# A change to a kernel

A Trainium2 kernel in raw Bass. Each change is traced through the code before it is run; then its result is given, and at the end why.

## The inputs

From the reference program:

~~~python
D_MODEL = 1024
BATCH = 1
SEQ = 256
DEPTH = 2
HEAD_DIM = 64
EPS = 1e-6
A_HEADS = 8
A_PATTERNS = ((128, 1), (512, 4), (2048, 16))
B_Q_HEADS = 8
B_KV_HEADS = 2
B_GROUP = B_Q_HEADS // B_KV_HEADS
B_WINDOW = 128
ATTN_BLOCK = 128
ROPE_THETA = 500000.0
ROT_DIM = HEAD_DIM // 4
C_HEADS = 8
C_KEY_DIM = D_MODEL // C_HEADS
C_VAL_DIM = D_MODEL // C_HEADS
C_CHUNK = 64
D_FF = (7 * D_MODEL) // 2
N_EXPERTS = 8
TOP_K = 2
MOE_BLOCK = 128
N_EVEN = (DEPTH + 1) // 2
N_ODD = DEPTH // 2
A_WIDTH = A_HEADS * HEAD_DIM
B_Q_WIDTH = B_Q_HEADS * HEAD_DIM
B_KV_WIDTH = B_KV_HEADS * HEAD_DIM
IN_ATTN = 3 * A_WIDTH + B_Q_WIDTH + 2 * B_KV_WIDTH
MIX_ATTN = A_WIDTH + B_Q_WIDTH
C_K_WIDTH = C_HEADS * C_KEY_DIM
C_V_WIDTH = C_HEADS * C_VAL_DIM
IN_REC = 2 * C_K_WIDTH + 2 * C_V_WIDTH
kernel_name = "hybrid_dilated_swa_hgrn2_moe"
~~~

The reference program's inputs, by name, type and shape:

~~~text
x: float32 [1, 256, 1024]
positions: int32 [1, 256]
g_mix: float32 [2, 1024]
g_ffn: float32 [2, 1024]
g_final: float32 [1024]
w_in_attn: float32 [1, 1024, 2304]
w_out_attn: float32 [1, 1024, 1024]
attn_sinks: float32 [1, 8]
w_in_rec: float32 [1, 1024, 4096]
rec_lower_bounds: float32 [2, 1024]
rec_norm_g: float32 [1, 1024]
w_out_rec: float32 [1, 1024, 1024]
w_gate_dense: float32 [1, 1024, 3584]
w_up_dense: float32 [1, 1024, 3584]
w_down_dense: float32 [1, 3584, 1024]
w_router: float32 [1, 1024, 8]
w_gate_moe: float32 [1, 8, 1024, 3584]
w_up_moe: float32 [1, 8, 1024, 3584]
w_down_moe: float32 [1, 8, 3584, 1024]
~~~

## The kernel

This version passes the check below. Parts that the changes do not touch are left out, as marked.

~~~python
from contextlib import ExitStack
import numpy as np
import concourse.bass as bass
from concourse import mybir
ALU = mybir.AluOpType
ACT = mybir.ActivationFunctionType
AX = mybir.AxisListType
F32 = mybir.dt.float32
F32R = mybir.dt.float32r
I32 = mybir.dt.int32
U32 = mybir.dt.uint32
U8 = mybir.dt.uint8
P = 128
TT = 2
TOK = P * TT
D = 1024
# ... lines 17 to 19 left out
AH, BH, KVH = 8, 8, 2
# ... lines 21 to 23 left out
CH = 8
# ... lines 25 to 28 left out
BLK = 512
RAW = 7
SPL = 3
FB = FF // BLK
FCH = FF // P
FFN_UNITS = 4 * FB + FCH // 2
LEAD = RAW + SPL
AHEAD = 3
LEVELS = 7
BIG = 3.0e38
# ... lines 39 to 45 stand in the diff
FILLER = {0: (6, 0), 1: (6, 1), 2: (7, 0), 3: (7, 1), 4: (8, 0), 5: (8, 1),
# ... lines 47 to 53 stand in the diff
    def at(self, key, less=0):
        c = self.count.get(key, 0) - less
        p = self.per.get(key, 0)
        return c if self.var is None or not p else self.var * p + c
# ... lines 58 to 67 left out
def spread(ap, dim, n):
    shape = list(ap.shape)
    assert shape[dim] == 1
    shape[dim] = n
    return ap.broadcast_to(shape)
def col_blocks(w, c0, n):
    v = w.rearrange("(k p) f -> p k f", p=P)
    return [v[:, h * 4:h * 4 + 4, c0:c0 + n] for h in range(2)]
def build(nc, x, positions, g_mix, g_ffn, g_final, w_in_attn, w_out_attn, attn_sinks, w_in_rec,
# ... lines 77 to 79 left out
    with ctx:
        def sb(name, shape, dt=F32):
            return ctx.enter_context(nc.sbuf_tensor(name, shape, dt))
        def sem(name):
            return ctx.enter_context(nc.semaphore(name))
# ... lines 85 to 87 left out
        X = sb("X", [P, TT, D])
        U = sb("U", [P, TT, D])
        t_hi = sb("t_hi", [P, KC, TOK], F32R)
        t_lo = sb("t_lo", [P, KC, TOK], F32R)
        h_hi = sb("h_hi", [P, 2, BLK], F32R)
        h_lo = sb("h_lo", [P, 2, BLK], F32R)
        work = sb("work", [P, 13312])
        ident = sb("ident", [P, P])
        tri = sb("tri", [P, P])
        ones = sb("ones", [P, P])
        slots = sb("slots", [P, P])
        iota8 = sb("iota8", [P, 8])
        lev_mask = sb("lev_mask", [P, LEVELS, P], U8)
# ... lines 101 to 103 left out
        posi = sb("posi", [P, TT], I32)
        posf = sb("posf", [P, TT])
        rope = sb("rope", [P, 8, TT, 8])
# ... lines 107 to 113 stand in the diff
        wr_hi, wr_lo = wr16[:, :, 0:NE], wr16[:, :, NE:2 * NE]
        ST = sb("ST", [P, TOK])
        lgT = sb("lgT", [2 * NE, TOK])
# ... lines 117 to 130 left out
        bank = [ctx.enter_context(nc.psum_tensor(f"bank{i}", [P, BLK], F32)) for i in range(8)]
# ... lines 132 to 144 left out
        qT = w_at(0, 2048)
        kT = w_at(2048, 2048)
        fT = w_at(4096, 2048)
        aT = w_at(8192, 2048)
        aX = w_at(10240, 1024)
        V = w_at(11264, 2048).rearrange("p (t n) -> p t n", t=TT)
        sq = w_at(0, 2048).rearrange("p (s n) -> p s n", s=4)
# ... lines 152 to 166 left out
        def proj_place(nb, t, src):
            first = (0, AH, 28, 2 * AH, 2 * AH + BH)[nb]
# ... lines 169 to 178 left out
        unit_done = sem("unit_done")
        full = [sem(f"full{i}") for i in range(8)]
        free = [sem(f"free{i}") for i in range(8)]
# ... lines 182 to 193 left out
        roped = sem("roped")
        mx_ready, ex_ready = sem("mx_ready"), sem("ex_ready")
        p_ready, pv_done, oh_done = sem("p_ready"), sem("pv_done"), sem("oh_done")
# ... lines 197 to 203 stand in the diff
        hh_done = sem("hh_done")
        wr_hi_d, wr_split = sem("wr_hi_d"), sem("wr_split")
        rt_d, rt_e = sem("rt_d"), sem("rt_e")
# ... lines 207 to 215 left out
        stream = []
        for nb in range(4):
            stream += col_blocks(wa, nb * BLK, BLK)
        stream += [wa.rearrange("(k p) f -> p k f", p=P)[:, :, 4 * BLK:4 * BLK + 256]]
        out_a = [col_blocks(w_out_attn[0], nb * BLK, BLK) for nb in range(2)]
        stream += [out_a[nb][h] for h in range(2) for nb in range(2)]
        for b in range(FB):
            stream += col_blocks(w_gate_dense[0], b * BLK, BLK) + col_blocks(w_up_dense[0], b * BLK, BLK)
        down = w_down_dense[0].rearrange("(u k p) n -> p u k n", p=P, k=2)
        stream += [down[:, u] for u in range(FCH // 2)]
        narrow = wrr.rearrange("(k p) f -> p k f", p=P)
        for first in (D, 0):
            stream += [narrow[:, :, first + 256 * j:first + 256 * j + 256] for j in range(4)]
# ... lines 229 to 236 stand in the diff
        FULLS = {GATE + 1: 1, UP + 1: 1, TR: 4, TR + 1: 3}
        ROUND = dict([(f"fill{b}", c) for b, c in FILLS.items()] + [(f"full{b}", c) for b, c in FULLS.items()],
# ... lines 239 to 245 stand in the diff
        def _(sp):
            n = Tally()
            xv = x[0].rearrange("(t p) d -> p t d", p=P)
            sp.dma_start(X[:, 0, :], xv[:, 0, :]).then_inc(x_in, 16)
            sp.dma_start(rows[0:16, :], g_mix.rearrange("l (k p) -> (l k) p", p=P)).then_inc(small_in, 16)
            sp.dma_start(rows[16:32, :], g_ffn.rearrange("l (k p) -> (l k) p", p=P)).then_inc(small_in, 16)
            sp.dma_start(X[:, 1, :], xv[:, 1, :]).then_inc(x_in, 16)
            sp.dma_start(rows[32:40, :], rec_norm_g.rearrange("l (k p) -> (l k) p", p=P)).then_inc(small_in, 16)
            sp.dma_start(rows[40:56, :], rec_lower_bounds.rearrange("l (k p) -> (l k) p", p=P)).then_inc(small_in, 16)
            def load(src, k):
                seen = n.step("unit")
                if k >= RAW:
                    sp.wait_ge(lo_done, n.at("unit", RAW))
# ... lines 259 to 268 left out
            uv = w_up_moe[0].rearrange("e (k p) f -> p e k f", p=P)
# ... lines 270 to 295 left out
        def _(pool):
            pool.memset(ident[:], 0.0).then_inc(pool_seq, 1)
            pool.memset(tri[:], 1.0).then_inc(pool_seq, 1)
            pool.memset(ones[:], 1.0).then_inc(consts, 1)
            pool.memset(epsc[:, 0:1], EPS).then_inc(consts, 1)
            pool.memset(epsc[:, 1:2], float(np.pi / 2)).then_inc(consts, 1)
# ... lines 302 to 315 left out
            pool.wait_ge(unit_done, 20)
# ... lines 317 to 324 left out
            for hf in range(2):
                pool.wait_ge(fg_done, 4 * (hf + 1))
                for lev in range(1, LEVELS):
                    w = 1024 >> (lev - 1)
                    below = tot[lev - 1][:, hf * w:(hf + 1) * w].rearrange("p (n two) -> p n two", two=2)
                    if lev > 1:
# ... lines 331 to 341 stand in the diff
                    pool.tensor_tensor(kv[:, :, 0, :], kv[:, :, 0, :], spread(tv[:, :, 1, :], 2, half),
                                       ALU.mult).then_inc(kr_done, 1)
            pool.wait_ge(rows_set, 1)
            pool.wait_ge(u_done, TT)
            pool.wait_ge(y_stored, 16)
            for t in range(TT):
                for r in range(2):
                    pool.indirect_dma_start(out=sent, out_offset=bass.IndirectOffsetOnAxis(ap=row_to[:, t, r:r + 1], axis=0),
                                            in_=U[:, t, :], in_offset=None).then_inc(rows_sent, 16)
# ... lines 351 to 355 left out
            with pool.Fori(0, before) as i:
                pool.wait_ge(unit_done, i * FFN_UNITS + (U0 + 4 * FB + 1 - FFN_UNITS))
                pool.dma_start(xrow, sent_v[:, bass.ds(i + 1, 1), :]).then_inc(row_block, 16)
                pool.wait_ge(free[YB], i + Y_FREED[0] + 1)
                pool.wait_ge(free[YB + 1], i + Y_FREED[1] + 1)
                pool.dma_start(done_v[:, bass.ds(i, 1), :], ybuf).then_inc(y_stored, 16)
            pool.wait_ge(unit_done, before * FFN_UNITS + (U0 + 4 * FB + 1 - FFN_UNITS))
# ... lines 363 to 372 left out
        def _(act):
            n = Tally()
            def link(ins):
                ins.then_inc(act_seq, 1)
                act.wait_ge(act_seq, n.step("seq"))
            def wait_full(b):
                n.step(f"fill{b}")
                act.wait_ge(full[b], n.step(f"full{b}"))
            def wait_units(k, *banks):
                saw_product(*banks)
                act.wait_ge(unit_done, unit_at(k))
            def unit_at(k):
                return k if n.var is None else n.var * FFN_UNITS + k
            def saw_product(*banks):
                for b in banks:
                    n.step(f"fill{b}")
            def drained(*banks):
                for b in banks:
                    act.wait_ge(free[b], n.at(f"fill{b}"))
            def saw(*banks):
                for b in banks:
                    n.step(f"fill{b}")
                    n.step(f"full{b}")
            def split_to(k):
                while n.count.get("u", 0) < k:
                    u = n.count["u"] = n.count.get("u", 0) + 1
                    n.step("unit")
                    r = (u - 1) % RAW
                    act.wait_ge(loaded[r], n.step(f"loaded{r}", 16))
                    if u > SPL:
                        act.wait_ge(unit_done, n.at("unit", SPL))
                    act.activation(w_hi[:, (u - 1) % SPL, :], raw[:, r, :], ACT.Copy).then_inc(hi_done, 1)
# ... lines 405 to 408 left out
            act.dma_start(wr[:], w_router[0].rearrange("(k p) e -> p k e", p=P)).then_inc(wr_in, 16)
            def rms(k):
                for t in range(TT):
# ... lines 412 to 419 stand in the diff
                    for c in range(2):
                        k = 2 * j + c
                        act.activation(t_hi[:, k, :], bank[TB[j]][:, c * TOK:(c + 1) * TOK], ACT.Copy,
                                       scale=col[:, gain + k:gain + k + 1]).then_inc(th_done, 1)
            saw(4)
            act.wait_ge(consts, 12)
            act.activation(epsc[:, 3:4], epsc[:, 0:1], ACT.Copy)
            act.wait_ge(free[4], 1)
            t_hi_part(0, first=0)
            split_to(SPL)
# ... lines 430 to 435 left out
            act.activation(rope[:, 6, :, :], rope[:, 4, :, :], ACT.Sin, scale=-1.0,
                           bias=epsc[:, 1:2]).then_inc(rope_s, 1)
            act.wait_ge(wr_in, 16)
            act.activation(wr_hi, wr[:], ACT.Copy).then_inc(wr_hi_d, 1)
            def place(nb, b):
                to, src = proj_place(nb, 0, bank[b])
                act.activation(to, src, ACT.Copy, scale=ss[:, 0, 4:5]).then_inc(free[b], 1)
# ... lines 443 to 463 left out
            for s in range(AH + BH + 3):
# ... lines 465 to 480 left out
                if s < AH + BH:
# ... lines 482 to 484 left out
                    act.activation(sc[:, k, 0:P], sc[:, k, 0:P], ACT.Exp, scale=SCALE,
                                   bias=att[:, k, 2:3], accum_out=att[:, k, 4:5]).then_inc(ex_ready, 1)
                    act.activation(sc[:, k, P:3 * P], sc[:, k, P:3 * P], ACT.Exp, scale=SCALE,
                                   bias=att[:, k, 3:4], accum_out=att[:, k, 5:6]).then_inc(ex_ready, 1)
                    if g:
                        act.activation(att[:, k, 8:10], att[:, k, 10:12], ACT.Exp,
                                       scale=SCALE).then_inc(ex_ready, 1)
# ... lines 492 to 495 left out
                if s == 6:
                    wait_units(9, 3)
                    for t in range(TT):
                        to, src = proj_place(4, t, bank[3][:, t * 256:(t + 1) * 256])
                        ins = act.activation(to, src, ACT.Copy, scale=ss[:, 0, 4 + t:5 + t])
                    ins.then_inc(free[3], 1)
                if s in SPLIT_AT:
                    split_to(SPLIT_AT[s])
            def out_proj(base, banks):
                split_to(base + 4)
                saw_product(*banks[0], *banks[1])
            def next_stage(k, gain, base, x_banks):
# ... lines 508 to 511 left out
                drained(*x_banks)
# ... lines 513 to 516 left out
            def ffn_dense(base):
                for b in range(FB):
                    split_to(base + 4 * b + 5)
                    wait_units(base + 4 * b + 2, GATE, GATE + 1)
                    for t in range(TT):
                        act.activation(H[:, t, b * BLK:(b + 1) * BLK], bank[GATE + t][:], ACT.Silu,
                                       scale=ss[:, 1, 4 + t:5 + t]).then_inc(free[GATE + t], 1)
# ... lines 524 to 531 left out
                saw_product(GATE, GATE + 1, YB, YB + 1)
# ... lines 533 to 537 left out
            saw(7)
            for j in range(4):
                split_to(55 + j + 1 + SPL)
                saw_product(j)
                drained(j)
                act.activation(fT[:, j * BLK:(j + 1) * BLK], fT[:, j * BLK:(j + 1) * BLK],
                               ACT.Sigmoid).then_inc(sg_done, 1)
            for j in range(4):
                split_to(59 + j + 1 + SPL)
                saw_product(4 + j)
# ... lines 548 to 577 stand in the diff
            act.dma_start(gf[:], g_final.rearrange("(o n) -> o n", o=1).broadcast_to([P, D])).then_inc(gf_in, 16)
            saw(5, 4, 5)
            act.wait_ge(rt_d, 1)
            act.activation(rt[:, 5, :, 0:1], rt[:, 4, :, 0:1], ACT.Exp).then_inc(rt_e, 1)
            def gather_hi():
                for m, b in enumerate((GATE + 1, UP + 1)):
                    wait_full(b)
                    for c in range(4):
                        k = 4 * m + c
                        act.activation(t_hi[:, k, 0:CAP], bank[b][:, c * P:(c + 1) * P], ACT.Copy,
                                       scale=col[:, 24 + k:25 + k]).then_inc(th_done, 1)
# ... lines 589 to 593 left out
            assert (n.count[f"fill{YB}"], n.count[f"fill{YB + 1}"]) == Y_FREED
            nr = act.value_load(nrounds[0:1, 0:1], min_val=NE, max_val=2 * NE)
            with act.Fori(0, nr) as i:
# ... lines 597 to 614 left out
                act.activation(ybuf[:, 0:BLK], bank[YB][:], ACT.Copy).then_inc(free[YB], 1)
# ... lines 616 to 618 left out
            for t in range(TT):
                saw(*LAST[t])
                drained(*LAST[t])
                link(act.activation(U[:, t, :], X[:, t, :], ACT.Square, accum_out=ss[:, 4, t:t + 1]))
                act.activation(ss[:, 4, 2 + t:3 + t], ss[:, 4, t:t + 1], ACT.Sqrt, scale=1.0 / D,
                               bias=epsc[:, 0:1]).then_inc(sq_done, 1)
        @block.vector
        def _(dve):
            n = Tally()
            def link(ins):
                ins.then_inc(dve_seq, 1)
                dve.wait_ge(dve_seq, n.step("seq"))
            def wait_full(b):
                n.step(f"fill{b}")
                dve.wait_ge(full[b], n.step(f"full{b}"))
            def wait_units(k, *banks):
                saw_product(*banks)
                dve.wait_ge(unit_done, unit_at(k))
            def unit_at(k):
                return k if n.var is None else n.var * FFN_UNITS + k
            def saw_product(*banks):
                for b in banks:
                    n.step(f"fill{b}")
            def drained(*banks):
                for b in banks:
                    dve.wait_ge(free[b], n.at(f"fill{b}"))
            def saw(*banks):
                for b in banks:
                    n.step(f"fill{b}")
                    n.step(f"full{b}")
            def split_to(k):
                while n.count.get("u", 0) < k:
                    u = n.count["u"] = n.count.get("u", 0) + 1
                    dve.wait_ge(hi_done, n.step("unit"))
                    s, r = (u - 1) % SPL, (u - 1) % RAW
                    dve.tensor_tensor(w_lo[:, s, :], raw[:, r, :], w_hi[:, s, :].bitcast(F32),
                                      ALU.subtract).then_inc(lo_done, 1)
            def inverse_rms(k):
# ... lines 657 to 664 stand in the diff
                    dve.wait_ge(th_done, n.step("th", 2))
                    for c in range(2):
                        k = 2 * j + c
                        ins = dve.scalar_tensor_tensor(
                            t_lo[:, k, :], bank[TB[j]][:, c * TOK:(c + 1) * TOK], col[:, gain + k:gain + k + 1],
                            t_hi[:, k, :].bitcast(F32), ALU.mult, ALU.subtract)
                        if c == 1:
                            ins.then_inc(free[TB[j]], 1)
# ... lines 673 to 686 left out
            dve.wait_ge(full[4], 1)
# ... lines 688 to 767 left out
            drained(0, 1, 2, 3)
# ... lines 769 to 780 left out
            for s in range(AH + BH + 3):
# ... lines 782 to 786 left out
                if s < AH + BH:
                    k, g = s % 3, s >= AH
                    if s >= 3:
                        dve.wait_ge(full[PB], n.at(f"full{PB}"))
                    wait_full(SB[s % 2])
                    bias, b = biasB if g else biasA, SB[s % 2]
# ... lines 793 to 795 left out
                    dve.tensor_tensor_reduce(out=sc[:, k, P:3 * P], in0=bank[b][:, P:3 * P], in1=bias[:, P:3 * P],
                                             scale=1.0, scalar=-BIG, op0=ALU.add, op1=ALU.max,
# ... lines 798 to 800 left out
                    drained(b)
# ... lines 802 to 831 left out
                if s == 6:
                    saw_product(3)
                    drained(3, 6, 7)
# ... lines 835 to 837 left out
            def out_proj(base, banks, last):
                split_to(base + 4)
                for nb in range(2):
                    wait_units(base + last[nb] + 1, *banks[nb])
                    for t in range(TT):
                        add_to_x(t, nb, banks[nb][t])
                    if nb == 0:
                        split_to(base + 4 + 2)
# ... lines 846 to 857 left out
            def h_block(b, t, up_bank, gate_bank, rs=None):
                drained(gate_bank)
# ... lines 860 to 897 left out
            drained(7)
# ... lines 899 to 904 left out
            for j in range(4):
# ... lines 906 to 908 left out
                for c in range(2):
                    hd = 2 * j + c
                    fc = fT[:, hd * TOK:(hd + 1) * TOK]
                    link(dve.tensor_scalar(fc, fc, lbc[:, 6, hd:hd + 1], lbc[:, 5, hd:hd + 1], ALU.mult, ALU.add))
                    dve.tensor_scalar(kT[:, hd * TOK:(hd + 1) * TOK], fc, -1.0, 1.0, ALU.mult,
                                      ALU.add).then_inc(fg_done, 1)
            for j in range(4):
                split_to(59 + j + 1 + SPL)
                scale_rows(qT, 59, j, 4 + j)
                dve.wait_ge(sg_done, 4 + j + 1)
                js = slice(j * BLK, (j + 1) * BLK)
                if j == 0:
                    dve.wait_ge(zeroed, 16 * ZEROED)
                    dve.wait_ge(y_stored, 16)
                dve.tensor_tensor(aT[:, js], qT[:, js], kT[:, js], ALU.mult).then_inc(qk_done, 1)
# ... lines 924 to 940 stand in the diff
                half = 1 << i
                qv = qT[:, hf * 1024:(hf + 1) * 1024].rearrange("p (n two h) -> p n two h", two=2, h=half)
                tv = tot[i][:, hf * (1024 >> i):(hf + 1) * (1024 >> i)].rearrange(
                    "p (n two o) -> p n two o", two=2, o=1)
                dve.tensor_tensor(qv[:, :, 1, :], qv[:, :, 1, :], spread(tv[:, :, 0, :], 2, half),
                                  ALU.mult).then_inc(qp_done, 1)
                at = aT[:, hf * 1024:(hf + 1) * 1024].rearrange("p (a n two h) -> p a n two h", a=8, two=2, h=half)
                mk = lev_mask[:, i, :].rearrange("p (a n two h) -> p a n two h", a=1, two=2, h=half)
# ... lines 949 to 993 stand in the diff
            inverse_rms(3)
            R = [rt[:, i] for i in range(12)]
            wait_full(5)
            dve.tensor_copy(R[0], bank[5][:, 0:16].rearrange("p (t e) -> p t e", t=TT)).then_inc(free[5], 1)
            drained(5)
# ... lines 999 to 1017 left out
            for t in range(TT):
                dve.tensor_scalar(U[:, t, :], X[:, t, :], ss[:, 3, 4 + t:5 + t], None, ALU.mult).then_inc(u_done, 1)
# ... lines 1020 to 1023 left out
            drained(4)
# ... lines 1025 to 1028 left out
            dve.reduce_max(cnt[:, 0:1], bank[5][:, 16:24], AX.X).then_inc(free[5], 1)
            drained(5)
# ... lines 1031 to 1059 left out
            def gather_lo():
                for m, b in enumerate((GATE + 1, UP + 1)):
                    wait_full(b)
                    dve.wait_ge(th_done, n.step("th", 4))
                    for c in range(4):
                        k = 4 * m + c
                        ins = dve.scalar_tensor_tensor(
                            t_lo[:, k, 0:CAP], bank[b][:, c * P:(c + 1) * P], col[:, 24 + k:25 + k],
                            t_hi[:, k, 0:CAP].bitcast(F32), ALU.mult, ALU.subtract)
                    ins.then_inc(free[b], 1)
# ... lines 1070 to 1084 left out
            with dve.Fori(0, nr) as i:
# ... lines 1086 to 1102 left out
                dve.tensor_copy(ybuf[:, BLK:D], bank[YB + 1][:]).then_inc(free[YB + 1], 1)
# ... lines 1104 to 1115 left out
            for t in range(TT):
                drained(*LAST[t])
# ... lines 1118 to 1122 left out
        def _(pe):
            n = Tally()
            def open_bank(b):
                last = n.at(f"fill{b}")
                n.step(f"fill{b}")
                if not (isinstance(last, int) and last == 0):
                    pe.wait_ge(free[b], last)
            def drained(*banks):
                for b in banks:
                    pe.wait_ge(free[b], n.at(f"fill{b}"))
            def unit():
                s = n.count.get("u", 0) % SPL
                n.count["u"] = n.count.get("u", 0) + 1
                pe.wait_ge(lo_done, n.step("unit"))
                return s
            def triple(o, lh, ll, rh, rl, start, stop):
# ... lines 1139 to 1146 stand in the diff
                    for c in range(2):
                        for t in range(TT):
                            k = 2 * j + c
                            last = pe.transpose(bank[TB[j]][:, c * TOK + t * P:c * TOK + (t + 1) * P],
                                                rows_of[:, t, k * P:(k + 1) * P], ident[:])
                    last.then_inc(full[TB[j]], 1)
            def cols_block(banks, tiles, n_cols=BLK, units=2, fresh=()):
                for b in banks:
                    open_bank(b)
                for h in range(units):
                    if fresh:
                        drained(*fresh[h * len(fresh) // 2:(h + 1) * len(fresh) // 2])
                    col_unit(banks, tiles, h, units, n_cols)
            def col_unit(banks, tiles, h, units, n_cols=BLK):
                s = unit()
                for t in range(tiles):
                    last = col_half(banks, t, h, units, s, n_cols)
                last.then_inc(unit_done, 1)
            def col_half(banks, t, h, units, s, n_cols=BLK, mixed=False):
                per = KC // units
                for k in range(per):
                    kk = h * per + k
                    wsl = slice(k * n_cols, (k + 1) * n_cols)
                    a_hi, a_lo = t_hi[:, kk, :], t_lo[:, kk, :]
                    if mixed:
                        a_hi, a_lo = outputs_at(t_hi, h_hi, kk), outputs_at(t_lo, h_lo, kk)
                    last = triple(bank[banks[t]][:, 0:n_cols], a_hi[:, t * P:(t + 1) * P],
                                  a_lo[:, t * P:(t + 1) * P], w_hi[:, s, wsl], w_lo[:, s, wsl],
                                  kk == 0, kk == KC - 1)
                return last
# ... lines 1177 to 1179 left out
            pe.transpose(bank[4][:, 0:56], rows[:], ident[0:56, 0:56]).then_inc(full[4], 1)
            pe.wait_ge(x_in, 16 * TT)
            transposes(X)
            def qk_transposes(j):
# ... lines 1184 to 1189 left out
                last.then_inc(full[QKT[j]], 1)
# ... lines 1191 to 1199 left out
            def filler(s):
# ... lines 1201 to 1215 left out
                else:
                    if u == 9 and t == 0:
                        drained(VB[(AH // 2 - 1) % 2])
                    open_bank(OUT_A[u - 9][t])
                    last = col_half(OUT_A[u - 9], t, 0, 2, slot[0], mixed=True)
                if t == 1:
                    last.then_inc(unit_done, 1)
            def scores(h):
# ... lines 1224 to 1227 left out
                if h == 0:
                    drained(*QKT[0:4])
                if h == AH:
                    drained(*QKT[4:7])
# ... lines 1232 to 1235 left out
                pe.matmul(bank[b][:, P:3 * P], qkT[pr, qc, P:TOK], qkT[pr, kc, :], start=True,
                          stop=True).then_inc(full[b], 1)
            slot = [0]
            for s in range(AH + BH + 3):
                if s < AH + BH and s != AH:
                    scores(s)
                if 0 <= s - 3 < AH + BH:
# ... lines 1243 to 1245 left out
                    if h == 0:
                        drained(4, 5)
                    drained(PB)
# ... lines 1249 to 1254 left out
                if 0 <= s - 2 < AH + BH:
# ... lines 1256 to 1261 left out
                    last.then_inc(full[PB], 1)
# ... lines 1263 to 1270 left out
            drained(*VB)
            for nb in range(2):
                col_unit(OUT_A[nb], TT, 1, 2)
            def hidden_transposes(g, tiles):
# ... lines 1275 to 1281 left out
                last.then_inc(full[TR + g % 2], 1)
            def down_units(g, tiles, ybanks, groups):
                drained(TR + g % 2)
                per = 4 // tiles
                for u in range(per // 2):
                    s = unit()
                    for c in range(2):
                        cc = u * 2 + c
                        for t in range(tiles):
                            for m in range(2):
                                hs = slice((cc * tiles + t) * P, (cc * tiles + t + 1) * P)
# ... lines 1293 to 1296 left out
                    last.then_inc(unit_done, 1)
# ... lines 1298 to 1306 left out
            for g in range(14):
                down_units(g, TT, (YB, YB + 1, GATE, GATE + 1), 14)
                if g + 2 < 14:
                    if g + 2 == 12:
                        drained(UP, UP + 1)
                    hidden_transposes(g + 2, TT)
            transposes(X, ((YB, GATE), (YB + 1, GATE + 1)))
            drained(TB[0], TB[1])
            for first in (0, 4):
                for j in range(4):
                    if first == 0 and j == 2:
                        pe.wait_ge(row_done, 2)
                        open_bank(7)
                        pe.matmul(bank[7][:, 0:TOK], ones[:], rs_row[:], start=True, stop=True).then_inc(full[7], 1)
                    open_bank(first + j)
                    s = unit()
                    for c in range(2):
                        for k in range(KC):
                            if first == j == c == 0 and k == KC // 2:
                                drained(TB[2], TB[3])
                            ws = slice(k * 256 + c * P, k * 256 + (c + 1) * P)
                            last = triple(bank[first + j][:, c * TOK:(c + 1) * TOK], w_hi[:, s, ws], w_lo[:, s, ws],
# ... lines 1329 to 1340 stand in the diff
                                         start=True, stop=True)
                else:
                    half = 1 << i
                    for c in range(8):
                        at = hf * 1024 + c * P
                        qv = qT[:, at:at + P].rearrange("p (n two h) -> p n two h", two=2, h=half)
# ... lines 1347 to 1378 stand in the diff
                    for c in range(4):
                        hd = 4 * hf + c
                        o = bank[b][:, c * P:(c + 1) * P]
                        vs = slice(hd * P, (hd + 1) * P)
                        if t == 1:
                            pe.matmul(o, aX[:, vs], V[:, 0, vs], start=True, stop=False)
# ... lines 1385 to 1393 stand in the diff
            for k in range(KC):
                if k % 4 == 0:
                    drained(TB[k // 2], TB[k // 2 + 1])
# ... lines 1397 to 1399 left out
            last.then_inc(full[6], 1)
            drained(6)
            open_bank(5)
# ... lines 1403 to 1405 left out
            last.then_inc(full[5], 1)
            open_bank(4)
# ... lines 1408 to 1411 left out
            pe.matmul(bank[4][:, 8:16], ones[:], m0, start=False, stop=True).then_inc(full[4], 1)
            open_bank(5)
            pe.matmul(bank[5][:, 16:24], ones[:], m0, start=True, stop=False)
            pe.matmul(bank[5][:, 16:24], ones[:], m1, start=False, stop=True).then_inc(full[5], 1)
            def gather():
                pe.wait_ge(s_done, 2)
                pe.wait_ge(u_done, TT)
                for m, b in enumerate((GATE + 1, UP + 1)):
# ... lines 1420 to 1425 left out
                    last.then_inc(full[b], 1)
            def row_transposes():
                pe.wait_ge(row_block, n.step("row", 16))
                for m, b in enumerate((GATE + 1, UP + 1)):
# ... lines 1430 to 1433 left out
                    last.then_inc(full[b], 1)
            def scatter(t, banks):
                for m, b in enumerate(banks):
                    open_bank(b)
                    pe.matmul(bank[b][:], ST[:, t * P:(t + 1) * P], ybuf[:, m * BLK:(m + 1) * BLK],
                              start=True, stop=True).then_inc(full[b], 1)
# ... lines 1440 to 1444 left out
            last.then_inc(full[TR], 1)
            pe.wait_ge(rounds_in, 1)
            nr = pe.value_load(nrounds[0:1, 0:1], min_val=NE, max_val=2 * NE)
            with pe.Fori(0, nr) as i:
# ... lines 1449 to 1458 left out
                for g in range(7):
                    down_units(g, 1, (YB, YB + 1), 7)
                    if g + 2 < 7:
                        if g + 2 == 6:
                            drained(UP)
# ... lines 1464 to 1466 left out
            drained(YB, YB + 1)
# ... lines 1468 to 1488 left out
~~~

## The check

Each version is built for the chip and then run in the instruction-level simulator with its race detector on. The run must end, and the outputs must be finite and agree with the reference within bounds. A version can fail by a data race, a semaphore race, a deadlock, NaN or inf, wrong values, a read of memory that it has not written, or a refusal by the build. The simulator fills memory that was never written with NaN and refuses most reads of bytes that still belong to an earlier tile.

## Change 1, to the kernel above

~~~diff
--- before.py
+++ after.py
@@ -39,7 +39,8 @@
 SCALE = HD ** -0.5
 GATE, UP, TR, YB = 0, 2, 4, 6
 TB = (4, 5, 2, 3)
-OB = (0, 1, 6, 7)
+OWN = (2, 3, 4, 7)
+OB = (5, 6, 4, 7)
 SB, PB, VB = (0, 1), 2, (4, 5)
 QKT = (0, 1, 2, 3, 6, 7, 3)
 OUT_A = ((3, 6), (7, 0))
@@ -47,7 +48,7 @@
           11: (9, 0), 12: (9, 1), 13: (10, 0), 15: (10, 1)}
 SPLIT_AT = {2: 10, 4: 11, 11: 12, 13: 13}
 LAST = ((TR, TR + 1), (GATE, UP))
-OUT_R = ((0, 1), (2, 3))
+OUT_R = ((0, 1), (6, 7))
 class Tally:
     def __init__(self):
         self.count, self.per, self.var = {}, {}, None
@@ -107,7 +108,6 @@
         ss = sb("ss", [P, 5, 8])
         rs_row = sb("rs_row", [P, TOK])
         ss16 = sb("ss16", [P, 3, TT, CH])
-        dg = sb("dg", [P, CH * TT])
         epsc = sb("epsc", [P, 4])
         wr = sb("wr", [P, KC, NE])
         wr16 = sb("wr16", [P, KC, 2 * NE], F32R)
@@ -197,7 +197,7 @@
         fg_done = sem("fg_done")
         qk_done = sem("qk_done")
         tot_done = sem("tot_done")
-        qp_done = sem("qp_done")
+        qp_done, near_done = sem("qp_done"), sem("near_done")
         lev_done = sem("lev_done")
         kr_done = sem("kr_done")
         osq_done, oss_done, ostd_done = sem("osq_done"), sem("oss_done"), sem("ostd_done")
@@ -229,8 +229,8 @@
         for first in (2 * D, 3 * D):
             for nb in range(2):
                 stream += col_blocks(wrr, first + nb * BLK, BLK)
-        for nb in range(2):
-            stream += col_blocks(w_out_rec[0], nb * BLK, BLK)
+        out_r = [col_blocks(w_out_rec[0], nb * BLK, BLK) for nb in range(2)]
+        stream += [out_r[nb][h] for h in range(2) for nb in range(2)]
         U0 = len(stream)
         assert FFN_UNITS % RAW == 0 and FFN_UNITS % SPL == 0
         FILLS = {GATE: 4, GATE + 1: 3 + 1, UP: 4, UP + 1: 3 + 1, TR: 4, TR + 1: 3, YB: 1, YB + 1: 1}
@@ -239,7 +239,7 @@
                      unit=FFN_UNITS)
         def level_bank(i, hf):
             return 4 + (1 + 2 * i + hf) % 4
-        Y_FREED = (11, 11)
+        Y_FREED = (12, 13)
         ZEROED = 2 * NE - 1 + NE + 1
         block = ctx.enter_context(nc.Block())
         @block.sync
@@ -331,11 +331,18 @@
                         pool.wait_ge(tot_done, hf * (LEVELS - 1) + lev - 1)
                     pool.tensor_tensor(tot[lev][:, hf * w // 2:(hf + 1) * w // 2], below[:, :, 0],
                                        below[:, :, 1], ALU.mult).then_inc(tot_done, 1)
+            for j in range(4):
+                pool.wait_ge(qp_done, j + 1)
+                pair = [w[:, j * BLK:(j + 1) * BLK].rearrange("p (n two) -> p n two", two=2) for w in (qT, kT)]
+                pool.tensor_tensor(aX[:, j * 256:(j + 1) * 256], pair[0][:, :, 1], pair[1][:, :, 0],
+                                   ALU.mult).then_inc(near_done, 1)
+            pool.wait_ge(near_done, 4)
             pool.wait_ge(tot_done, 2 * (LEVELS - 1))
             for lev in range(LEVELS):
                 for hf in range(2):
                     half = 1 << lev
-                    pool.wait_ge(lev_done, 2 * lev + hf + 1)
+                    if lev:
+                        pool.wait_ge(lev_done, 2 * lev + hf + 1)
                     kv = kT[:, hf * 1024:(hf + 1) * 1024].rearrange("p (n two h) -> p n two h", two=2, h=half)
                     tv = tot[lev][:, hf * (1024 >> lev):(hf + 1) * (1024 >> lev)].rearrange(
                         "p (n two o) -> p n two o", two=2, o=1)
@@ -412,8 +419,8 @@
                     link(act.activation(U[:, t, :], X[:, t, :], ACT.Square, accum_out=ss[:, k, t:t + 1]))
                 act.activation(ss[:, k, 2:4], ss[:, k, 0:2], ACT.Sqrt, scale=1.0 / D,
                                bias=epsc[:, 0:1]).then_inc(sq_done, 1)
-            def t_hi_part(gain, first=None):
-                for j in range(4):
+            def t_hi_part(gain, first=None, parts=range(4)):
+                for j in parts:
                     if j == 2 and first is not None:
                         split_to(first + 1)
                     wait_full(TB[j])
@@ -548,30 +555,38 @@
                 drained(4 + j)
                 act.activation(qT[:, j * BLK:(j + 1) * BLK], qT[:, j * BLK:(j + 1) * BLK],
                                ACT.Silu).then_inc(sg_done, 1)
-            for nb in range(4):
-                split_to(63 + min(2 * nb + 2, 7) + SPL)
-                wait_units(63 + 2 * nb + 2, 2 * nb % 4, 2 * nb % 4 + 1)
+            def evict(nb):
+                saw_product(2 * nb % 4, 2 * nb % 4 + 1)
+                act.wait_ge(unit_done, 63 + 2 * nb + 2)
                 cs = slice(nb % 2 * BLK, (nb % 2 + 1) * BLK)
                 for t in range(TT):
                     act.activation((V if nb < 2 else U)[:, t, cs], bank[2 * nb % 4 + t][:],
                                    ACT.Copy if nb < 2 else ACT.Silu,
                                    scale=ss[:, 2, 4 + t:5 + t]).then_inc(free[2 * nb % 4 + t], 1)
-            saw(4)
+            def squares(t):
+                for f4 in (2 * t, 2 * t + 1):
+                    wait_full(OB[f4])
+                    act.activation(sq[:, f4, :], bank[OB[f4]][:], ACT.Square).then_inc(osq_done, 1)
+            saw(*OWN)
+            split_to(65 + SPL)
+            evict(0)
+            split_to(67 + SPL)
+            evict(1)
+            split_to(68 + SPL)
             for i in range(LEVELS + 1):
                 saw_product(level_bank(i, 0), level_bank(i, 1))
-            def o_rms(f4):
-                t, hf = f4 // 2, f4 % 2
-                act.wait_ge(oss_done, f4 + 1)
-                act.activation(ss16[:, 1, t, 4 * hf:4 * hf + 4], ss16[:, 0, t, 4 * hf:4 * hf + 4], ACT.Sqrt,
-                               scale=1.0 / P, bias=epsc[:, 0:1]).then_inc(ostd_done, 1)
-            act.activation(epsc[:, 2:3], epsc[:, 0:1], ACT.Sqrt)
-            for f4, b in enumerate(OB):
-                wait_full(b)
-                act.activation(sq[:, f4, :], bank[b][:], ACT.Square).then_inc(osq_done, 1)
-                if f4:
-                    o_rms(f4 - 1)
-            o_rms(3)
-            t_hi_part(32)
+            squares(0)
+            squares(1)
+            split_to(69 + SPL)
+            act.wait_ge(oss_done, 4)
+            act.activation(ss16[:, 1], ss16[:, 0], ACT.Sqrt, scale=1.0 / P, bias=epsc[:, 0:1]).then_inc(ostd_done, 1)
+            evict(2)
+            split_to(70 + SPL)
+            t_hi_part(32, parts=(0, 1))
+            split_to(71 + SPL)
+            evict(3)
+            split_to(72 + SPL)
+            t_hi_part(32, parts=(2, 3))
             out_proj(71, OUT_R)
             next_stage(3, 24, U0, OUT_R[0] + OUT_R[1])
             saw(6)
@@ -657,8 +672,8 @@
                 dve.wait_ge(sq_done, k + 1)
                 dve.reciprocal(ss[:, k, 4:6], ss[:, k, 2:4]).then_inc(rs_done, 1)
                 dve.wait_ge(rs_done, k + 1)
-            def t_lo_part(gain, first=None):
-                for j in range(4):
+            def t_lo_part(gain, first=None, parts=range(4)):
+                for j in parts:
                     if j == 2 and first is not None:
                         split_to(first + 1)
                     wait_full(TB[j])
@@ -924,17 +939,19 @@
                 dve.wait_ge(qk_done, j + 1)
                 dve.wait_ge(fg_done, 2 * (j + 1))
                 dve.tensor_tensor(qT[:, js], qT[:, js], fT[:, js], ALU.mult).then_inc(qp_done, 1)
-            def own():
-                wait_full(4)
-                dve.tensor_copy(dg[:], bank[4][:, 0:CH * TT]).then_inc(free[4], 1)
-                drained(4)
-                link(dve.tensor_tensor(aT[:].rearrange("p (n c) -> p n c", c=P),
-                                       spread(ident[:].rearrange("p (o c) -> p o c", o=1), 1, CH * TT),
-                                       spread(dg[:].rearrange("p (n o) -> p n o", o=1), 2, P), ALU.mult))
+            def own(j):
+                wait_full(OWN[j])
+                dve.tensor_tensor(aT[:, j * BLK:(j + 1) * BLK].rearrange("p (n c) -> p n c", c=P),
+                                  spread(ident[:].rearrange("p (o c) -> p o c", o=1), 1, 4),
+                                  bank[OWN[j]][:].rearrange("p (n c) -> p n c", c=P),
+                                  ALU.mult).then_inc(free[OWN[j]], 1)
             def level(i, hf):
                 lb = level_bank(i, hf)
                 saw_product(lb)
-                dve.wait_ge(lev_done, 2 * i + hf + 1)
+                if i == 0:
+                    dve.wait_ge(near_done, 4)
+                else:
+                    dve.wait_ge(lev_done, 2 * i + hf + 1)
                 if i == LEVELS:
                     dve.tensor_copy(aX[:, hf * BLK:(hf + 1) * BLK], bank[lb][:]).then_inc(free[lb], 1)
                     return
@@ -949,45 +966,51 @@
                 pb = bank[lb][:].rearrange("p (a n h) -> p a n h", a=8, h=half)
                 if i:
                     drained(level_bank(i - 1, hf))
+                else:
+                    dve.wait_ge(lev_done, hf + 1)
+                    drained(*OWN)
                 dve.copy_predicated(at[:, :, :, 1, :], spread(mk[:, :, :, 1, :], 1, 8), pb).then_inc(free[lb], 1)
             dve.wait_ge(tot_done, 2 * (LEVELS - 1))
-            for u in range(8):
-                if u == 7:
-                    level(LEVELS - 1, 0)
-                    level(LEVELS - 1, 1)
-                if u < 7:
-                    split_to(63 + u + 1 + SPL)
-                if u % 2:
-                    saw_product(u // 2 % 2 * 2, u // 2 % 2 * 2 + 1)
-                if u == 1:
-                    own()
-                if u:
-                    for hf in range(2):
-                        level(u - 1 if u < 7 else LEVELS, hf)
-            def o_sums(f4):
-                t, hf = f4 // 2, f4 % 2
-                saw(OB[f4])
-                dve.wait_ge(osq_done, f4 + 1)
-                dve.reduce_sum(ss16[:, 0, t, 4 * hf:4 * hf + 4],
-                               sq[:, f4, :].rearrange("p (h v) -> p h v", h=4), AX.X).then_inc(oss_done, 1)
-            def o_scaled(f4):
-                t, hf = f4 // 2, f4 % 2
-                dve.wait_ge(ostd_done, f4 + 1)
-                hs = slice(4 * hf, 4 * hf + 4)
-                link(dve.reciprocal(ss16[:, 2, t, hs], ss16[:, 1, t, hs]))
-                for c in range(4):
-                    hd = 4 * hf + c
-                    uv = U[:, t, hd * P:(hd + 1) * P]
-                    ins = dve.scalar_tensor_tensor(uv, bank[OB[f4]][:, c * P:(c + 1) * P], ss16[:, 2, t, hd:hd + 1],
-                                                   uv, ALU.mult, ALU.mult)
-                ins.then_inc(free[OB[f4]], 1)
+            for j in range(4):
+                if j == 2:
+                    split_to(63 + SPL)
+                own(j)
+            split_to(64 + SPL)
+            for i in range(LEVELS + 1):
+                for hf in range(2):
+                    level(i, hf)
+                if i in (2, 4, 6, 7):
+                    split_to((65, 66, 67, 68)[i // 2 - 1 if i < 7 else 3] + SPL)
+            def o_sums(t):
+                for f4 in (2 * t, 2 * t + 1):
+                    saw(OB[f4])
+                    dve.wait_ge(osq_done, f4 + 1)
+                    dve.reduce_sum(ss16[:, 0, t, 4 * (f4 % 2):4 * (f4 % 2) + 4],
+                                   sq[:, f4, :].rearrange("p (h v) -> p h v", h=4), AX.X).then_inc(oss_done, 1)
+            def o_scaled(hf):
+                drained(2 * hf, 2 * hf + 1)
+                for t in range(TT):
+                    f4 = 2 * t + hf
+                    for c in range(4):
+                        hd = 4 * hf + c
+                        uv = U[:, t, hd * P:(hd + 1) * P]
+                        ins = dve.scalar_tensor_tensor(uv, bank[OB[f4]][:, c * P:(c + 1) * P],
+                                                       ss16[:, 2, t, hd:hd + 1], uv, ALU.mult, ALU.mult)
+                    ins.then_inc(free[OB[f4]], 1)
+            saw_product(0, 1, 2, 3, 0, 1, 2, 3)
             o_sums(0)
-            for f4 in range(4):
-                if f4 < 3:
-                    o_sums(f4 + 1)
-                o_scaled(f4)
-            t_lo_part(32)
-            out_proj(71, OUT_R, (1, 3))
+            o_sums(1)
+            split_to(69 + SPL)
+            dve.wait_ge(ostd_done, 1)
+            link(dve.reciprocal(ss16[:, 2], ss16[:, 1]))
+            o_scaled(0)
+            split_to(70 + SPL)
+            t_lo_part(32, parts=(0, 1))
+            split_to(71 + SPL)
+            o_scaled(1)
+            split_to(72 + SPL)
+            t_lo_part(32, parts=(2, 3))
+            out_proj(71, OUT_R, (2, 3))
             t_lo_part(24)
             wait_full(6)
             dve.tensor_copy(lgT[:], bank[6][0:2 * NE, 0:TOK]).then_inc(free[6], 1)
@@ -1139,8 +1162,8 @@
                 pe.matmul(o, lh, rh, start=start, stop=False)
                 pe.matmul(o, lh, rl, start=False, stop=False)
                 return pe.matmul(o, ll, rh, start=False, stop=stop)
-            def transposes(rows_of, halves=((), ())):
-                for j in range(4):
+            def transposes(rows_of, halves=((), ()), parts=range(4)):
+                for j in parts:
                     if j % 2 == 0:
                         drained(*halves[j // 2])
                     open_bank(TB[j])
@@ -1329,12 +1352,16 @@
                                           t_hi[:, k, :], t_lo[:, k, :], k == 0, k == KC - 1)
                     last.then_inc(unit_done, 1)
             def level(i, hf):
-                pe.wait_ge(qp_done, 4 + (2 * (i - 1) + hf + 1 if i else 0))
                 if i:
+                    pe.wait_ge(qp_done, 4 + 2 * (i - 1) + hf + 1)
                     pe.wait_ge(kr_done, 2 * (i - 1) + hf + 1)
+                else:
+                    pe.wait_ge(near_done, 2 * hf + 2)
                 lb = level_bank(i, hf)
                 open_bank(lb)
-                if i == LEVELS:
+                if i == 0:
+                    last = pe.matmul(bank[lb][:], ones[:], aX[:, hf * BLK:(hf + 1) * BLK], start=True, stop=True)
+                elif i == LEVELS:
                     for c in range(4):
                         at = (4 * hf + c) * TOK
                         last = pe.matmul(bank[lb][:, c * P:(c + 1) * P], kT[:, at:at + P], qT[:, at + P:at + TOK],
@@ -1347,32 +1374,18 @@
                         last = pe.matmul(bank[lb][:, c * P // 2:(c + 1) * P // 2].rearrange("p (n h) -> p n h", h=half),
                                          kT[:, at:at + P], qv[:, :, 1, :], start=True, stop=True)
                 last.then_inc(lev_done, 1)
-            def own_products():
-                pe.wait_ge(qk_done, 4)
-                open_bank(4)
-                for c in range(CH * TT):
-                    last = pe.matmul(bank[4][:, c:c + 1], aT[:, c * P:(c + 1) * P], ones[:, 0:1],
-                                     start=True, stop=True)
-                last.then_inc(full[4], 1)
-            for nb in range(4):
-                ba = 2 * nb % 4
-                open_bank(ba)
-                open_bank(ba + 1)
-                for h in range(2):
-                    u = 2 * nb + h
-                    s = unit()
-                    col_half([ba, ba + 1], 0, h, 2, s)
-                    if u == 7:
-                        level(LEVELS - 1, 0)
-                        level(LEVELS - 1, 1)
-                    col_half([ba, ba + 1], 1, h, 2, s).then_inc(unit_done, 1)
-                    if u == 1:
-                        own_products()
-                    if u:
-                        for hf in range(2):
-                            level(u - 1 if u < 7 else LEVELS, hf)
-            for t in range(TT):
+            def own_products(j):
+                pe.wait_ge(qk_done, j + 1)
+                open_bank(OWN[j])
+                pe.matmul(bank[OWN[j]][:], ones[:], aT[:, j * BLK:(j + 1) * BLK], start=True,
+                          stop=True).then_inc(full[OWN[j]], 1)
+            def level_pair(i):
+                for hf in range(2):
+                    level(i, hf)
+            def outputs(t):
                 drained(*(level_bank(LEVELS - 1 + t, hf) for hf in range(2)))
+                if t == 0:
+                    drained(2, 3)
                 for hf in range(2):
                     b = OB[2 * t + hf]
                     open_bank(b)
@@ -1385,9 +1398,45 @@
                         last = pe.matmul(o, aT[:, hd * TOK + t * P:hd * TOK + (t + 1) * P], V[:, t, vs],
                                          start=t == 0, stop=True)
                     last.then_inc(full[b], 1)
-            transposes(U, ((OB[0], OB[2]), (OB[1], OB[3])))
+            own_products(0)
+            own_products(1)
+            for u in range(8):
+                ba = u // 2 * 2 % 4
+                if u % 2 == 0:
+                    open_bank(ba)
+                    open_bank(ba + 1)
+                s = unit()
+                col_half([ba, ba + 1], 0, u % 2, 2, s)
+                if u == 0:
+                    own_products(2)
+                elif u < 4:
+                    level_pair(2 * u - 1)
+                elif u == 4:
+                    level_pair(LEVELS)
+                elif u == 5:
+                    outputs(1)
+                elif u == 7:
+                    transposes(U, ((OB[0], OB[2]), ()), parts=(0, 1))
+                col_half([ba, ba + 1], 1, u % 2, 2, s).then_inc(unit_done, 1)
+                if u == 0:
+                    own_products(3)
+                    level_pair(0)
+                elif u < 4:
+                    level_pair(2 * u)
+                elif u == 4:
+                    outputs(0)
+            drained(TB[0], TB[1])
             for nb in range(2):
-                cols_block([2 * nb, 2 * nb + 1], TT, fresh=TB if nb == 0 else ())
+                for b in OUT_R[nb]:
+                    open_bank(b)
+                s = unit()
+                col_half(OUT_R[nb], 0, 0, 2, s)
+                if nb == 1:
+                    transposes(U, parts=(2, 3))
+                col_half(OUT_R[nb], 1, 0, 2, s).then_inc(unit_done, 1)
+            drained(TB[2], TB[3])
+            for nb in range(2):
+                col_unit(OUT_R[nb], TT, 1, 2)
             transposes(X, OUT_R)
             pe.wait_ge(wr_split, 1)
             open_bank(6)
~~~

### Trace

**Step 1. Hunks in order.**
- Constants: `OWN=(2,3,4,7)`, `OB=(5,6,4,7)`, `OUT_R=((0,1),(6,7))`.
- `dg` goes; semaphore `near_done` is added.
- Stream: `out_r` becomes half-major.
- `Y_FREED` becomes (12, 13).
- Pool: a near product into `aX`; level 0 loses its `lev_done` wait.
- ACT: `t_hi_part` gets `parts`; `evict`, `squares` and one Sqrt over `ss16` replace the old loops.
- DVE: `t_lo_part` gets `parts`; `own(j)`, `level`, split points, `o_sums`, `o_scaled` and `out_proj` last (2, 3) change.
- PE: `transposes` gets `parts`; level 0 runs from `aX`; `own_products(j)`, `outputs(t)` and the interleaved unit loop are new.

**Step 2. Do the own products give the same diagonal?** `pe.matmul(bank[OWN[j]][:], ones[:], aT[:, j*BLK...])` puts each column's sum over 128 partitions on every partition. The multiply by `ident`, spread over 4 chunks of 128, keeps row c of column c. Four j cover 16 chunks, as `CH * TT` did. The output is 512 fp32, one bank. The DVE has one PSUM input (`bank`) and one SBUF input (`ident`), which the Trainium skill's PSUM page allows. `own(j)` overwrites only block j, after `wait_full(OWN[j])`, so the PE's read is finished.

**Step 3. Level 0.** Pool writes `aX[:, j*256...] = qT odd * kT even`, 256 columns per j. PE hf=0 waits `near_done >= 2` and reads columns 0–511 (j=0,1); hf=1 waits 4. The ones matmul sums over keys' features on every row, and `pb` is 8×64×1 = 512, matching the masked odd columns. qT already holds q·f (`qp_done` j+1), as the old matmul had after `qp_done` 4.

**Step 4. Without `lev_done`, can Pool change kT too early?** At level 0 the PE now reads `aX`, not kT. kT's other readers are DVE's aT product, which precedes `qp_done`, and Pool's own near product, behind `pool.wait_ge(near_done, 4)`. On qT, DVE waits `near_done` 4 before it multiplies, so Pool's read is over. PE level 1 waits `qp_done` 5/6 and `kr_done` 1/2. The hazard is covered.

**Step 5. `aX` reuse.** `aX` is columns 10240–11263, with aT below and V from 11264. The placement of `tot` is in left-out lines. Pool's first write follows `qp_done` 1, after DVE's `zeroed` and `y_stored` waits. The later copy at i=LEVELS follows `lev_done` 15, beyond the level 0 reads.

**Step 6. Does copy_predicated follow own's aT writes?** At i=0 DVE does `drained(*OWN)`, which waits for the four `free` increments carried by the own instructions. For i≥1, `drained(level_bank(i-1, hf))` orders successive levels. `level_bank`: level 0 is 5,6; level 1 is 7,4; level 6 is 5,6; level 7 is 7,4. OWN's 4 and 7 are reopened at level 1 only after `open_bank` sees own's free.

**Step 7. Deadlock in the unit pipeline?** Units are 64+u. ACT's split u waits `unit_done` u−3.
- Entering, lo_done reaches 66 from `split_to(59+j+1+SPL)`, so `split_to(63+SPL)` adds nothing. PE u=0 needs lo 64, and own 2 and 3 follow it.
- DVE `split_to(67)` needs unit_done 64, incremented before own 3.
- DVE takes 68 after level 2: this needs unit_done 65, and level 2 is issued after unit 65.
- 69 after level 4 needs unit 66, already issued. 70 after level 6 needs unit 67, likewise.
- PE u=4 needs lo 68 and banks 0,1, freed by `evict(0)`, which ACT reaches at unit 65. Level 7 then needs DVE's level 6.
- 71 needs unit 68, finished after level 7 is issued, and DVE asks for it after level 7.
- ACT takes 70 (unit 67), `evict(1)`, 71 (unit 68), then squares.
No cycle so far.

**Step 8. Outputs and their inputs.** `outputs(0)`: `drained(5,6)` closes aT; `drained(2,3)` closes V's second half; u=4's `open_bank(0)`, `open_bank(1)` closed its first half. `outputs(1)` drains 7,4, which carry the `aX` copies. ACT's `sq` covers qT's columns, but `full[5]` comes after level 7's qT reads in PE order, and the matmuls complete in program order per the Trainium skill's TensorE page.

**Step 9. The tail.** ACT: squares, split 72 (unit 69), `oss_done` 4, Sqrt, `evict(2)` at unit_done 69, split 73 (unit 70). DVE: o_sums, split 72, reciprocal with `link`, `o_scaled(0)` behind `drained(0,1)`. PE's u=7 needs only lo 71, then `transposes` drains OB[0]=5 and OB[2]=4, exactly the banks `o_scaled(0)` frees. So heads 0–3 of U are ready for parts 0,1.

**Step 10. Is t_hi overwritten while u=7 still reads it?** ACT and DVE write k 0–3 after the transposes in the middle of u=7. u=7 has h=1, so `kk = h * per + k` is 4–7. u=6, the last reader of 0–3, completed before `full[4]` could rise. The ranges are disjoint. Parts 2,3 (k 4–7) come after unit 71.

**Step 11. Parts 2,3 pass no `halves`; who orders U heads 4–7?** In nb=1, `open_bank(6)` and `open_bank(7)` wait for OB[1] and OB[3], freed by `o_scaled(1)`. Banks 2,3 wait for `evict(3)`. Both are met: DVE split 74 needs unit 71; split 75 needs unit 72, incremented before those opens. Unit 73 needs lo 73, taken before t_lo parts 0,1. After that `drained(TB[2], TB[3])` precedes units 74,75.

**Step 12. Weight order and counts.** The stream is now nb0h0, nb1h0, nb0h1, nb1h1, matching units 72–75. `wait_units(71+2+1)` is 74 for nb0, 75 for nb1. Accumulations stay open in 0,1,6, and 7 is already opened by `open_bank`, while the transposes use 2,3: no shared bank. Bank 6 gains one fill (OUT_R) to 12; bank 7 gains two (OWN, OUT_R) to 13, so the assert holds. The ACT and DVE tallies record the same fills through `saw(*OWN)`, `evict`, `squares`, `saw_product(0,1,2,3,0,1,2,3)`. `transposes(X, OUT_R)` drains (0,1) then (6,7), the x-halves required.

**Step 13. Remainders.** `ostd_done` is raised once and waited once; `near_done` comes from Pool alone. The removed Sqrt into `epsc[:, 2:3]` has no printed reader. SBUF shrinks.

**Step 14. Weighing.** No fault was found. The riskiest access is the early write of t_hi k 0–3 during u=7, closed by `kk = h * per + k` with h=1. Next is U's second half, closed by `open_bank(b)` over OUT_R[1]. The forecast is a pass, with residual doubt over left-out lines.

Verdict before the run: it passes the check (chance of passing: 88 in 100).

### Result

The version passed the check. It also gave the right result on a Trainium2 chip.

## Why change 1 passed

A near version deadlocked:

~~~text
DeadlockException: Deadlock detected!
simulate(): machine quiescent with 9 timeline(s) still parked — deadlock:
  Core 0: PE waits for ACT, ACT waits for PE.
  The program has branches, so an instruction said to be still to come may never run.
  Core 0: PE is stuck at I-5912 (EventSemaphore, just before kernel.py:1173): free6 (Sem131) is 10 and must be >= 11. ACT I-1778 (Activation, kernel.py:630) would add 1, but comes 169 instructions after I-1417, where ACT is stuck; 2 more instructions would add to it.
[cut]
~~~

From that version to this one:

~~~diff
--- before.py
+++ after.py
@@ -1433,5 +1433,5 @@
                 col_half(OUT_R[nb], 0, 0, 2, s)
                 if nb == 1:
-                    transposes(U, ((), (OB[1], OB[3])), parts=(2, 3))
+                    transposes(U, parts=(2, 3))
                 col_half(OUT_R[nb], 1, 0, 2, s).then_inc(unit_done, 1)
             drained(TB[2], TB[3])
~~~

The easiest place to break is the transposition of U's heads 4–7, placed inside the second output unit. Before it, `o_scaled(1)` must have finished with banks 6 and 7, which are also `OUT_R[1]`. The order comes from `for b in OUT_R[nb]: open_bank(b)`: `open_bank` reads the fill count before its own `n.step`, so it waits only for earlier fills. `transposes(U, parts=(2, 3))` then adds no bank wait beyond `open_bank(TB[j])`.

The near version passed `((), (OB[1], OB[3]))`, so `drained(6, 7)` ran after those opens had counted the new fill. The message fits: free6 is 10, and 11 is asked for. The 10 is what `open_bank(6)` had just accepted; the eleventh free belongs to the output product that PE is still accumulating. That product still needs unit 75, which PE issues later. ACT, likely in `wait_full(TB[2])`, needs the transposes PE has not issued, so neither moves.

The deciding rule comes from the code: `drained` counts a fill just opened, `open_bank` does not count the one it opens. Heads 0–3 may keep `((OB[0], OB[2]), ())`, since banks 5 and 4 are drained there before `open_bank(TB[j])` counts a new fill.

The trace in hindsight. The forecast was right. Step 11 decided it: it asked who orders U's second half and answered with `open_bank(6)` and `open_bank(7)`, which wait for OB[1] and OB[3], the line the passing version shows to be sufficient. It did not mention that a `drained` placed there would wait on the newly counted fill. Recounted: `unit_done` 74 and 75, `level_bank` 5,6 and 7,4, splits 68 to 71, `Y_FREED` 12 and 13. Step 5 leaves the placement of `tot` to left-out lines, and step 13's `epsc[:, 2:3]` rests on printed lines only. The pass settles both doubts for the simulated run, and the chip run gave the right result.

To carry over. When a transpose or other read is moved between opening a PSUM bank and finishing its accumulation, check whether each wait on that bank's frees was counted before or after the new fill. A wait counted after it asks for the unfinished product itself.
